# A change to a kernel

A Trainium2 kernel in raw Bass. Each change is traced through the code before it is run; then its result is given, and at the end why.

## The inputs

From the reference program:

~~~python
D_MODEL = 1024
BATCH = 1
SEQ = 256
DEPTH = 2
HEAD_DIM = 64
N_MIX_HEADS = D_MODEL // HEAD_DIM
CONV_WIDTH = D_MODEL // 4
CONV_GROUPS = CONV_WIDTH // HEAD_DIM
RET_HEADS = (N_MIX_HEADS - CONV_GROUPS) // 2
MOBA_HEADS = N_MIX_HEADS - CONV_GROUPS - RET_HEADS
RET_WIDTH = RET_HEADS * HEAD_DIM
MOBA_WIDTH = MOBA_HEADS * HEAD_DIM
IN_COLS = 4 * RET_WIDTH + 3 * MOBA_WIDTH + 3 * CONV_WIDTH
CONV_K = 3
RET_CHUNK = 128
MOBA_BLOCK = 256
MOBA_TOPK = 3
MOBA_Q_CHUNK = 16
REL_BUCKETS = 32
REL_MAX_DIST = 128
ROPE_BASE = 10000.0
D_FF = 256 * ((8 * D_MODEL // 3 + 255) // 256)
DN_ALPHA = (2.0 * DEPTH) ** 0.25
DN_BETA = (8.0 * DEPTH) ** -0.25
LN_EPS = 1e-5
F32 = jnp.float32
CTX_LEN = 256
GRID_W = 64
N_Q_HEADS = 8
N_KV_HEADS = 2
GQA_GROUP = N_Q_HEADS // N_KV_HEADS
Q_WIDTH = N_Q_HEADS * HEAD_DIM
KV_WIDTH = N_KV_HEADS * HEAD_DIM
CONV_WIDTH_2 = D_MODEL - Q_WIDTH
CONV_KERNEL = 31
IN_COLS_2 = Q_WIDTH + 2 * KV_WIDTH + 2 * CONV_WIDTH_2
Q_BLOCK = 128
def setup_inputs(seed=0):
    out = dict(first_inputs(seed))
    for name, value in second_inputs(seed + 1).items():
        if name != "x":
            out[name + "_2"] = value
    return out
def setup_inputs(seed=0):
    import zlib
    import numpy as np
    out = dict(_drawn_inputs(seed))
    spreads = {}
    factors = {'rel_bias': 3.522,
     'q_gain_2': 8.0,
     'k_gain_2': 8.0,
     'conv_b_2': 3.861,
     'ln_g_2': 4.602,
     'ln_b_2': 5.14,
     'beta_attn_2': 5.265,
     'beta_conv_2': 5.383,
     'final_g_2': 2.825}
    for name, (base, spread) in spreads.items():
        noise = np.random.default_rng([zlib.crc32(name.encode()), seed]).standard_normal(out[name].shape)
        drawn = base * np.exp(spread * noise) if base else spread * noise
        out[name] = __import__('jax').numpy.asarray(drawn.astype(out[name].dtype))
    for name, factor in factors.items():
        out[name] = (out[name] * factor).astype(out[name].dtype)
    return out
~~~

## The kernel

This version passes the check below. Parts that the changes do not touch are left out, as marked.

~~~python
from collections import namedtuple
from contextlib import ExitStack
import concourse.bass as bass
import numpy as np
from concourse import mybir
F32 = mybir.dt.float32
I32 = mybir.dt.int32
U32 = mybir.dt.uint32
ALU = mybir.AluOpType
ACT = mybir.ActivationFunctionType
AX = mybir.AxisListType.X
P = 128
D = 1024
S = 256
TT = S // P
DK = D // P
L = 2
# ... lines 18 to 27 left out
QH, KVH = 8, 2
QW, KVW = QH * HD, KVH * HD
# ... lines 30 to 35 left out
PICKS = EH * TOPK
# ... lines 37 to 39 left out
RING = 8
MORE_ROWS = 3
BESIDE = RING + TT + MORE_ROWS
# ... lines 43 to 64 left out
    done, before, plan = [0] * on_vector, None, []
    for n, groups in parts:
# ... lines 67 to 76 left out
LEFT = 26
LEFT_FIRST, LEFT_SECOND = 5, 8
def left_slot(i):
    return i if i < RING else 2 + (i - RING) % (RING - 2)
FRESH = len(SLOT_FROM_TO) - BESIDE
ROWS_LANDED = [len(range(i, L * 2 * PICKS - LEFT, BESIDE)) + sum(left_slot(j) == i for j in range(LEFT)) for i in range(BESIDE)]
FOUND = [(0, 0, 1), (0, 1, 2)] + [(t, 2 * q, 2 * q + 2) for t in range(TT) for q in range(4) if t + q]
UPS = 3
# ... lines 85 to 93 stand in the diff
C_COS1, C_SIN1 = C_IOTA + 16, C_IOTA + 16 + TT * 32
C_COS2, C_SIN2 = C_SIN1 + TT * 32, C_SIN1 + 2 * TT * 32
C_END = C_SIN2 + TT * 32
PER_LAYER = ("inputs_loaded rows_loaded late_rows_loaded stored groups_done dve_step silu_ready gates_loaded stat_ready "
             "root_ready norm_ready xT_ready cols_ready proj_ready conv_in_ready rot_ready qkT_ready max_ready probs_ready "
             "probsT_ready ret_ready conv_ready conv_read pad_ready diag_ready act_in_ready act_out_ready merged_ready "
# ... lines 100 to 110 left out
    def of(self, *name):
        return self.at[name]
class Banks:
    def __init__(self, pe, banks):
        self.pe, self.banks, self.i, self.read_out = pe, banks, 0, {}
    def take(self, sem, value):
        b = self.banks[self.i % len(self.banks)]
        self.i += 1
        self.hold(b, sem, value)
# ... lines 120 to 124 left out
        self.banks, self.i = [x for x in self.in_turn() if x != b], 0
    def put_back(self, b):
        self.banks, self.i = [b] + self.in_turn(), 0
    def hold(self, b, sem, value):
        if b in self.read_out:
            self.pe.wait_ge(*self.read_out[b])
        self.read_out[b] = (sem, value)
# ... lines 132 to 145 left out
def program(nc, A, out):
    with ExitStack() as ctx:
        named = {}
        def sem(name):
            return ctx.enter_context(nc.semaphore(name))
# ... lines 151 to 154 left out
        mod_stored = [sem(f"mod_stored{i}") for i in range(2)]
        row_landed = [sem(f"row_landed{i}") for i in range(BESIDE)]
        pair_landed = [sem(f"pair_landed{i}") for i in range(FRESH)]
        first_loaded = [sem(f"first_loaded{i}") for i in range(WS)]
        raw_loaded = sem("raw_loaded")
        small_loaded = sem("small_loaded")
        gains_loaded = sem("gains_loaded")
        x_loaded = sem("x_loaded")
        cleared = sem("cleared")
        consts_loaded = sem("consts_loaded")
        mod_read = sem("mod_read")
        mod_loaded = [sem(f"mod_loaded{i}") for i in range(3)]
        mod_bias_loaded = sem("mod_bias_loaded")
        keys_loaded = sem("keys_loaded")
        up_loaded = [sem(f"up_loaded{i}") for i in range(UPS)]
        down_loaded = [sem(f"down_loaded{i}") for i in range(2)]
# ... lines 171 to 176 stand in the diff
        out_stored = sem("out_stored")
        def layer_signals(which):
            return Signals(weights_loaded=[sem(f"weights_loaded{i}_{which}") for i in range(WS)],
                           **{name: sem(f"{name}_{which}") for name in PER_LAYER})
        layers = [layer_signals(l) for l in range(L)]
# ... lines 182 to 197 left out
        X = sbuf("X", [P, TT, D])
        W = sbuf("W", [P, WS, WCOL])
        XT = sbuf("XT", [P, DK, S])
        CT = sbuf("CT", [P, DK, S])
        ROWS = sbuf("ROWS", [P, RING, D])
        MORE = sbuf("MORE", [P, MORE_ROWS, D])
# ... lines 204 to 213 left out
        XF = X[:].rearrange("p t d -> p (t d)")
        MODB = XF[0:1, 0:D]
# ... lines 216 to 219 left out
        KV = sbuf("KV", [P, 2 * D])
# ... lines 221 to 224 left out
        x_dram = A["x"].rearrange("o (t p) d -> p (o t) d", p=P)
# ... lines 226 to 240 left out
        def transposes(pe, s, banks, groups, name, src, n_k, sem_, base, width=P):
# ... lines 242 to 261 left out
        def first_load(sp, c, layer):
            if layer < L:
                name, n = "w_in", 512
                sp.dma_start(wslot(c, DK, n), wview(name, layer, c * 512, n)).then_inc(first_loaded[c], 16)
            else:
                name, o, n = CHUNKS2[c]
                sp.dma_start(wslot(c, DK, n), wview(name, layer - L, o, n)).then_inc(first_loaded[c], 16)
# ... lines 269 to 284 left out
        def pair_slot(n):
            slot = ROW_AT[n].slot
            if slot == SLOT_MORE:
                return MORE[:, 0:2, :].rearrange("p r d -> p (r d)")
# ... lines 289 to 303 left out
        def beside_slot(l, n):
            i = (l * 2 * PICKS + n) % BESIDE
            return ROWS[:, i, :] if i < RING else ACC[:, i - RING, :] if i < RING + TT else MORE[:, i - RING - TT, :]
# ... lines 307 to 309 left out
        def left_in(engine, i):
            slot = left_slot(i)
            beside = (L * 2 * PICKS - LEFT - 1 - slot) // BESIDE + 1
            engine.wait_ge(row_landed[slot], 16 * (beside + (1 if i < RING else 2 + (i - RING) // (RING - 2))))
# ... lines 314 to 318 left out
        def mod_half(g):
            s0 = {LOWER: 0, UPPER: 2}[MOD_HOME[g]]
            return W[:, s0:s0 + 2, :].rearrange("p s n -> p (s n)").rearrange("p (j k n) -> p j k n", j=MODP, k=DK)
        def mod_piece(g, j):
            if MOD_HOME[g] in PIECES:
# ... lines 324 to 334 stand in the diff
            l, i = divmod(g, MODS_N)
            n = P * D * D // P
            return A["w_mod_2"][l, i * n:(i + 1) * n].rearrange("(p j k n) -> p j k n", p=P, j=MODP, k=DK)
        def mod_load_piece(sp, g, j):
            sp.dma_start(mod_piece(g, j), mod_src(g)[:, j]).then_inc(mod_landed(g), 16)
        def mod_load(sp, g):
            if MOD_HOME[g] in PIECES:
                for j in range(MODP):
                    mod_load_piece(sp, g, j)
            else:
                sp.dma_start(mod_half(g), mod_src(g)).then_inc(mod_landed(g), 16)
        def mod_bias(sp, g):
            l, i = divmod(g, MODS_N)
            sp.dma_start(mod_bias_row(g), A["b_mod_2"][l:l + 1, i * D:(i + 1) * D]).then_inc(mod_bias_loaded, 16)
        def mod_pe(pe, s, banks, groups, g):
            pe.wait_ge(mod_landed(g), 16 * sum(MODP if MOD_HOME[i] in PIECES else 1 for i in range(g + 1) if mod_landed(i) is mod_landed(g)))
            pe.wait_ge(mod_bias_loaded, 16 * max(g + 1, MOD_SETUP))
# ... lines 352 to 361 left out
            ins.then_inc(s.groups_done, groups.mark("mod", g))
            groups.at["mod", g, "bank"] = b
        def mod_act(act, s, groups, g):
            act.wait_ge(s.groups_done, groups.of("mod", g))
            if g >= 2:
                act.wait_ge(mod_stored[g % 2], 32 * (g // 2))
            nc.scalar.copy(mod_rows_of(g), PS[:, groups.at["mod", g, "bank"], 0:MODW]).then_inc(mod_read, 1)
            act.wait_ge(mod_read, g + 1)
            l, i = divmod(g, MODS_N)
# ... lines 371 to 373 left out
        def mod_stored_to(engine, g):
            engine.wait_ge(mod_stored[0], 32 * (g // 2 + 1))
            if g:
                engine.wait_ge(mod_stored[1], 32 * ((g + 1) // 2))
# ... lines 378 to 381 left out
        def stream_buffers(ph, latent):
            B = {}
            B["KTC"] = KV[:, 0:L * KVH * S].rearrange("p (l h s) -> p l h s", l=L, h=KVH)
            B["VC"] = KV[:, L * KVH * S:KV_WORDS].rearrange("p (l t n) -> p l t n", l=L, t=TT)
            B["QR"] = sbuf("QR", [P, TT, QW + 2 * KVW], at=ph)
            B["T1"] = PROD[:, 0:TT * 320].rearrange("p (t n) -> p t n", t=TT)
            B["QKT"] = sbuf("QKT", [P, 2 * D], at=ph)
            B["QT"] = B["QKT"][:, 0:D].rearrange("p (k s) -> p k s", k=QH // 2)
            B["KT"] = B["QKT"][:, D:2 * D].rearrange("p (h s) -> p h s", h=KVH)
# ... lines 391 to 393 left out
            B["SUM"] = sbuf("SUM", [P, 2, TT * QH], at=ph)
            B["NMAX"] = sbuf("NMAX", [P, TT * QH], at=ph)
# ... lines 396 to 401 left out
            B["ROW"] = [ACC[:, 0, :], ACC[:, 1, :], sbuf("ROW", [P, D], at=ph)[:]]
            AR = ROWS[:].rearrange("p k d -> p (k d)")
            B["U"] = AR[:, 0:2048].rearrange("p (j s) -> p j s", j=8)
            B["PAD"] = AR[:, 2048:2048 + 4 * (S + 2 * HALO)].rearrange("p (j s) -> p j s", j=4)
            B["PR"] = AR[:, 4096:5120].rearrange("p (i n) -> p i n", i=2)
            B["PT"] = AR[:, 5120:6144].rearrange("p (i n) -> p i n", i=2)
            B["T2"] = AR[:, 4096:4736].rearrange("p (t n) -> p t n", t=TT)
            B["Y"] = AR[:, 6144:7168].rearrange("p (t n) -> p t n", t=TT)
            B["O"] = AR[:, 7168:8192].rearrange("p (t n) -> p t n", t=TT)
            B["SC"] = [AR[:, 0:2048], AR[:, 2048:4096]]
            B["QPT"] = AR[:, 6144:8192].rearrange("p (t h s) -> p t h s", t=TT, h=EH)
            B["CAND"] = B["HOT"] = B["QR"][:].rearrange("p t n -> p (t n)")[:, 1024:1280] if latent else AR[:, 4096:6144]
            B["KPT"] = B["QR"][:].rearrange("p t n -> p (t n)")[:, 0:1024].rearrange("p (h k) -> p h k", h=EH)
            B["KEYS"] = B["PROJ2"][:, 0:1024]
            if latent:
                B["EARLY"] = {SLOT_ROWS: AR[:, 2 * D:4 * D], SLOT_G: G[:, 0:2 * D], SLOT_PROJ: B["PROJ2"][:, 0:2 * D],
                              SLOT_KV: KV[:, 0:2 * D], SLOT_QKT: B["QKT"][:], SLOT_PROBS: AR[:, 4 * D:6 * D]}
# ... lines 419 to 426 left out
        HEADS = [[(0, 2), (2, 4), (4, 8)], [(0, 4), (4, 8)]]
        HEADS2 = [[(0, 1), (1, 2), (2, 4), (4, 6), (6, 8)], [(0, 2), (2, 4), (4, 6), (6, 8)]]
# ... lines 429 to 436 stand in the diff
            for j in range(CW2 // P):
                nc.tensor.transpose(PS[:, b, j * 34:j * 34 + 34], COLR[:, j * P:(j + 1) * P], ident[0:34, 0:34])
# ... lines 439 to 451 left out
        def stream_pe_in(pe, s, banks, groups, B, beside=None, first=0, turned=0):
            for i, (c, t) in enumerate(PROJ2_ORDER):
# ... lines 454 to 461 left out
                matmul_rows(pe, b, (0, n), lambda k: XT[:, k, t * P:(t + 1) * P],
# ... lines 463 to 467 left out
            for i, j in enumerate(U_ORDER):
# ... lines 469 to 474 left out
                matmul_rows(pe, b, (0, S), lambda k: wslot(c, DK, 512)[:, k, (j % 4) * P:(j % 4 + 1) * P],
                            lambda k: XT[:, k, :], DK).then_inc(s.groups_done, groups.mark("u", j))
                groups.at["u", j, "bank"] = b
            if beside:
                beside(banks, 0)
            pe.wait_ge(s.qkT_ready, 3)
        def context_mixer_pe(pe, s, banks, groups, B, beside):
            n = TT * QH
            nk, nb = S, S // P
            def score(i):
                t, h = divmod(i, QH)
                q0 = HD * (h % 2)
                b = banks.take(s.probs_ready, i + 1)
                nc.tensor.matmul(PS[:, b, 0:nk], B["QT"][q0:q0 + HD, h // 2, t * P:(t + 1) * P],
                                 B["KT"][q0:q0 + HD, h // (QH // KVH), 0:nk], start=True, stop=True
                                 ).then_inc(s.groups_done, groups.mark("score", i))
                groups.at["score", i, "bank"] = b
# ... lines 492 to 498 left out
            def sum_values(j):
                t, h = divmod(j, QH)
                pe.wait_ge(s.probsT_ready, j + 1)
                kv = h // (QH // KVH)
# ... lines 503 to 506 left out
            def product(name, sem, t):
                k0 = {"o": 0, "y": 4}[name]
                for c in range(2):
                    if name == "o" and t == 0:
                        weights_in(pe, s, 4 + c, 1)
                    b = banks.take(sem, t * 2 + c + 1)
# ... lines 513 to 515 left out
            for i in range(0, n + 2, 2):
                if i < n:
                    score(i)
                    score(i + 1)
                if i in MOD_STEPS:
                    beside(banks, 1 + MOD_STEPS.index(i))
# ... lines 522 to 526 left out
            pe.wait_ge(s.conv_ready, 1)
# ... lines 528 to 532 left out
                groups.at["convT", t, "bank"] = b
            pe.wait_ge(s.merged_ready, 1)
            transposes(pe, s, banks, groups, "oT", lambda t, k: B["O"][:, t, k * P:(k + 1) * P], 4, s.catT_ready, 0)
# ... lines 536 to 541 stand in the diff
                for h in range(4):
                    o = (g * 4 + h) * P
                    ins = nc.tensor.transpose(PS[:, b, h * P:(h + 1) * P], B["KEYS"][:, o:o + P], ident)
# ... lines 545 to 552 left out
            for t in range(TT):
# ... lines 554 to 557 left out
                if t == 0:
                    beside(banks, MOD_BETWEEN)
        def peer_pe(pe, s, banks, groups, B, heads, first=0):
# ... lines 561 to 569 left out
            def queries(t, u, within=None):
# ... lines 571 to 575 left out
                for h in range(h0, h1):
# ... lines 577 to 579 left out
                    ins = matmul_rows(pe, b, ((h - h0) * P, (h - h0 + 1) * P), lambda k: wslot(2 + j, DK, 512)[:, k, i * P:(i + 1) * P],
                                      lambda k: XT[:, k, t * P:(t + 1) * P], DK)
# ... lines 582 to 600 left out
        def latent_mixer_pe(pe, s, banks, groups, B, first):
            nb = 2 * S // P
            turn_h, queries, key_scores = peer_pe(pe, s, banks, groups, B, HEADS2, first)
            def score(i):
                t, h = divmod(i, QH)
                q0 = HD * (h % 2)
                b = banks.take(s.probs_ready, i + 1)
                nc.tensor.matmul(PS[:, b, 0:2 * S], B["QT"][q0:q0 + HD, h // 2, t * P:(t + 1) * P],
                                 B["KT"][q0:q0 + HD, h // (QH // KVH), 0:2 * S], start=True, stop=True
                                 ).then_inc(s.groups_done, groups.mark("score", i))
                groups.at["score", i, "bank"] = b
# ... lines 612 to 626 left out
            def sum_values(j):
                t, h = divmod(j, QH)
                pe.wait_ge(s.probsT_ready, j + 1)
                kv = h // (QH // KVH)
# ... lines 631 to 646 left out
            def product(name, t, c, sem, value):
# ... lines 648 to 651 left out
                b = banks.take(sem, value)
# ... lines 653 to 675 left out
            pe.wait_ge(s.conv_ready, 2)
# ... lines 677 to 726 left out
        def stream_sp(sp, s, groups, B, l, who, beside=None, first=0, left=False, before=None):
# ... lines 728 to 733 left out
            def gates():
                for i in range(3):
                    sp.dma_start(B["ROW"][i], m[:, (2 + i) * D:(3 + i) * D].to_broadcast([P, D])).then_inc(s.gates_loaded, 16)
# ... lines 737 to 739 left out
            if beside:
                beside(late_chunk, gates)
# ... lines 742 to 759 left out
        def stream_act_turn(act, s, groups, B, t):
            act.wait_ge(s.cols_ready, 1)
            for j in range(2):
                act.wait_ge(s.groups_done, groups.of("xT", t, j))
                for k in range(4 * j, 4 * j + 4):
                    ins = nc.scalar.activation(XT[:, k, t * P:(t + 1) * P], PS[:, groups.at["xT", t, j, "bank"], k % 4 * P:(k % 4 + 1) * P],
# ... lines 766 to 775 left out
        def stream_act_in(act, s, groups, B, nk, beside=None, left=False, turned=0, rooted=0):
# ... lines 777 to 783 left out
            def queries_turned():
                for j in range(3):
# ... lines 786 to 789 left out
                    else:
                        nc.scalar.copy(B["KT"][:, :, nk - S:nk], PS[:, b, :].rearrange("p (k s) -> p k s", k=KVH)
# ... lines 792 to 802 left out
            if beside:
                beside(0)
        def context_mixer_act(act, s, groups, B, beside):
            bank = bank_for(act, s, groups)
            n, nk = TT * QH, S
# ... lines 808 to 814 left out
            def exps(i):
# ... lines 816 to 818 left out
                nc.scalar.activation(B["PR"][:, i % 2, 0:nk], PS[:, groups.at["score", i, "bank"], 0:nk], ACT.Exp,
# ... lines 820 to 826 left out
            for i in range(0, n + 2, 2):
                if i in MOD_STEPS:
                    beside(1 + MOD_STEPS.index(i))
# ... lines 830 to 844 left out
                    nc.scalar.activation(H[:, t, c * 512:(c + 1) * 512], PS[:, b, :], ACT.Copy, scale=ri[:, 0, t:t + 1]).then_inc(s.y_read, 1)
            for g in range(2):
                b = bank("keys", g)
# ... lines 848 to 853 stand in the diff
            for t in range(TT):
                h_turned(t)
                if t == 0:
# ... lines 857 to 860 left out
                if t == 0:
                    beside(MOD_BETWEEN)
        def peer_act(act, s, groups, B, heads):
            bank = bank_for(act, s, groups)
            def h_turned(t):
                for j in range(2):
                    b = bank("hT", t, j)
                    nc.scalar.copy(XT[:, 4 * j:4 * j + 4, t * P:(t + 1) * P], PS[:, b, :].rearrange("p (k s) -> p k s", k=4)
# ... lines 869 to 885 left out
        def latent_mixer_act(act, s, groups, B, left, first_softmax):
# ... lines 887 to 889 left out
            def exps(i):
# ... lines 891 to 893 left out
                nc.scalar.activation(B["PR"][:, i % 2, 0:nk], PS[:, groups.at["score", i, "bank"], 0:nk], ACT.Exp,
# ... lines 895 to 915 left out
            for i in range(0, QH + 2, 2):
# ... lines 917 to 919 left out
                if i < QH:
# ... lines 921 to 923 left out
            nc.scalar.activation(B["U"][:, 3, :], PS[:, 5, 0:S], ACT.Identity, bias=B["COLC"][:, 3, TAPS2:TAPS2 + 1]).then_inc(s.conv_ready, 1)
# ... lines 925 to 951 left out
            for i in range(QH, TT * QH + 2, 2):
                if i == QH + 4:
                    first_softmax()
                if i > QH:
                    probs_turned(i - 2)
                    probs_turned(i - 1)
                if i < TT * QH:
# ... lines 959 to 983 left out
        def stream_pool(pool, s, groups, B, left=False):
            if left:
                for i in range(LEFT):
                    if i >= RING:
                        pool.wait_ge(left_used, i - RING + 3)
# ... lines 989 to 1042 left out
        def stream_dve_in(dve, s, link, norms, groups, B, SRC, l, latent, stage, left=False, turned=0):
# ... lines 1044 to 1090 left out
            if latent:
                for h in range(KVH):
                    nc.vector.tensor_copy(B["KT"][:, h, 0:S], B["KTC"][:].rearrange("p l h s -> p (l h) s")[:, bass.ds(l * KVH + h, 1), :].rearrange("p o s -> p (o s)"))
                link(nc.vector.tensor_copy(B["V"][:, 0:TT, :], B["VC"][:].rearrange("p l t n -> p l (t n)")[:, bass.ds(l, 1), :].rearrange("p o n -> p (o n)").rearrange("p (t n) -> p t n", t=TT)))
            dve.sem_inc(s.rot_ready, 1)
        def conv_for(dve, s, link, B):
# ... lines 1097 to 1111 left out
            def taps_done():
                dve.wait_ge(s.dve_step, link.count.value())
                dve.sem_inc(s.conv_ready, 1)
            return pad, taps, taps_done
        def context_mixer_dve(dve, s, link, norms, groups, B, SRC):
            statistic, inverse, inverse_root, sum_squares = norms
            pad, taps, taps_done = conv_for(dve, s, link, B)
            n, nk = TT * QH, S
# ... lines 1120 to 1123 left out
            for i in range(n):
                dve.wait_ge(s.groups_done, groups.of("score", i))
                nc.vector.tensor_reduce(B["NMAX"][:, i:i + 1], PS[:, groups.at["score", i, "bank"], 0:nk], AX, ALU.max,
                                        negate=True).then_inc(s.max_ready, 1)
                if i % 2:
                    taps(CONTEXT_TAPS[3 + i // 2])
# ... lines 1130 to 1136 stand in the diff
                link(nc.vector.bn_stats(B["BN"][:, t, 0:6], PS[:, groups.at["convT", t, "bank"], :]))
                link(nc.vector.bn_aggr(B["BN"][:, t, 6:8], B["BN"][:, t, 0:6]))
            statistic(nc.vector.tensor_copy(st[:, 1, 0:TT], B["BN"][:, :, 7]))
            dve.wait_ge(s.groups_done, groups.of("pv", n - 1))
            link(nc.vector.reciprocal(B["SUM"][:, 1, :], B["SUM"][:, 0, :]))
            for t in range(TT):
                ins = nc.vector.tensor_tensor(B["O"][:, t, :].rearrange("p (h d) -> p h d", h=QH),
                                              PS[:, 6 + t, :].rearrange("p (h d) -> p h d", h=QH),
                                              B["SUM"][:, 1, t * QH:(t + 1) * QH].rearrange("p (h o) -> p h o", o=1).to_broadcast([P, QH, HD]), ALU.mult)
# ... lines 1146 to 1160 left out
            link(nc.vector.tensor_scalar(B["ROW"][2], B["ROW"][2], 1.0, None, ALU.add))
            for t in range(TT):
# ... lines 1163 to 1169 left out
                link(nc.vector.tensor_tensor(H[:, t, :], H[:, t, :], B["ROW"][0], ALU.mult))
# ... lines 1171 to 1173 left out
                link(nc.vector.scalar_tensor_tensor(H[:, t, :], SRC[:, t, :], r[:, 0:1], B["ROW"][2], ALU.mult, ALU.mult))
                nc.vector.tensor_tensor(H[:, t, :], H[:, t, :], B["ROW"][1], ALU.add).then_inc(s.h_ready, 1)
        def latent_mixer_dve(dve, s, link, norms, groups, B, SRC):
            statistic, inverse, _, _ = norms
            pad, taps, taps_done = conv_for(dve, s, link, B)
            def maximum(i):
                dve.wait_ge(s.groups_done, groups.of("score", i))
                nc.vector.tensor_reduce(B["NMAX"][:, i:i + 1], PS[:, groups.at["score", i, "bank"], 0:2 * S], AX, ALU.max,
# ... lines 1182 to 1195 left out
            def merge_heads(t):
                dve.wait_ge(s.groups_done, groups.of("pv", t * QH + QH - 1))
                link(nc.vector.reciprocal(B["SUM"][:, 1, t * QH:(t + 1) * QH], B["SUM"][:, 0, t * QH:(t + 1) * QH]))
                nc.vector.tensor_tensor(B["O"][:, t, :].rearrange("p (h d) -> p h d", h=QH),
                                        PS[:, 6 + t, :].rearrange("p (h d) -> p h d", h=QH),
                                        B["SUM"][:, 1, t * QH:(t + 1) * QH].rearrange("p (h o) -> p h o", o=1).to_broadcast([P, QH, HD]), ALU.mult
# ... lines 1202 to 1212 left out
            def scaled_h(t, i):
                r = inverse(i, 1)
                link(nc.vector.scalar_tensor_tensor(H[:, t, :], SRC[:, t, :], r[:, 0:1], B["ROW"][2], ALU.mult, ALU.mult))
            def shifted_h(t):
                nc.vector.tensor_tensor(H[:, t, :], H[:, t, :], B["ROW"][1], ALU.add).then_inc(s.h_ready, 1)
# ... lines 1218 to 1223 left out
            for i in range(0, QH, 2):
# ... lines 1225 to 1239 left out
            link(nc.vector.tensor_scalar(B["ROW"][2], B["ROW"][2], 1.0, None, ALU.add))
# ... lines 1241 to 1245 left out
            link(nc.vector.tensor_tensor(H[:, 0, :], H[:, 0, :], B["ROW"][0], ALU.mult))
# ... lines 1247 to 1261 left out
                link(nc.vector.scalar_tensor_tensor(H[:, 1, :], H[:, 1, :], ri[:, 0, 1:2], B["ROW"][0], ALU.mult, ALU.mult))
# ... lines 1263 to 1389 left out
        with ExitStack() as ph:
            BC = stream_buffers(ph, False)
            CX = sbuf("CX", [P, TT, D], at=ph)
            of_context = Groups()
            AR = ROWS[:].rearrange("p k d -> p (k d)")
# ... lines 1395 to 1401 stand in the diff
            REL = BC["TV"][:].rearrange("p g k -> p (g k)")[0:REL_BUCKETS + 1, 0:MOBA_H]
            BUCK = EIF[0:REL_BUCKETS + 1, 0:2 * S - 1]
            RELT = VF[0:MOBA_H, 0:2 * S - 1]
# ... lines 1405 to 1411 stand in the diff
                pe.wait_ge(s.silu_ready, 1)
                b = banks.take(s.cols_ready, 1)
                nc.tensor.transpose(PS[:, b, 0:16], SCS, ident[0:16, 0:16]).then_inc(s.groups_done, groups.mark("sc"))
# ... lines 1415 to 1421 left out
                for g in range(MOD_SETUP):
# ... lines 1423 to 1435 left out
            def bias_act(act):
# ... lines 1437 to 1441 left out
                act.dma_start(bias_dram[:, 0:5 * NB], AR[:, 6 * D:6 * D + 5 * NB]).then_inc(s.stored, 16)
                act.dma_start(bias_dram[:, 5 * NB:6 * NB], HANK[5]).then_inc(s.stored, 16)
            def setup_sp(sp):
# ... lines 1445 to 1448 left out
                for g in range(MOD_SETUP):
                    mod_bias(sp, g)
                sp.dma_start(CX[:], ctx_dram).then_inc(ctx_loaded, 16)
                for g in range(MOD_SETUP):
                    mod_load(sp, g)
                small_rows(sp, 0)
                for c in range(WS):
                    first_load(sp, c, L)
                sp.wait_ge(s.groups_done, of_setup.of("mod", MOD_SETUP - 1))
                mod_bias(sp, MOD_SETUP)
                mod_load(sp, MOD_SETUP)
            def setup_act(act):
# ... lines 1461 to 1471 left out
                for g in range(MOD_SETUP):
# ... lines 1473 to 1484 left out
            def context_pe_cols(pe, banks):
                s, groups = layers[1], of_context
# ... lines 1487 to 1493 left out
                for g in range(MOD_SETUP):
# ... lines 1495 to 1500 left out
            def context_dve_cols(dve):
                s, groups = layers[1], of_context
                dve.wait_ge(s.groups_done, groups.of("modT"))
                for g in range(MOD_SETUP):
                    src = PS[:, groups.at["modT", "bank"], 2 * g * P:2 * (g + 1) * P].rearrange("p (h j w) -> p h j w", h=2, j=MODP)[:, :, :, 1]
                    dst = BC["MODC"][:, 8 * g:8 * g + 8].rearrange("p (j h) -> p h j", h=2)
                    nc.vector.tensor_scalar(dst, src, float(g), None, ALU.add)
                nc.vector.tensor_copy(BC["COLC"][:].rearrange("p j n -> p (j n)"), PS[:, groups.at["cols", "bank"], 0:136]).then_inc(s.cols_ready, 1)
            def context_pe(pe):
                s, groups = layers[1], of_context
                banks = Banks(pe, [0, 1, 2, 3, 4, 5])
                setup_pe(pe, banks)
                for t in range(TT):
                    stream_pe_turn(pe, s, banks, groups, BC, t)
                context_pe_cols(pe, banks)
                def beside(banks, i):
# ... lines 1517 to 1523 stand in the diff
            def context_sp(sp):
                s, groups = layers[1], of_context
                setup_sp(sp)
                def beside(late_chunk, gates):
                    sp.wait_ge(s.groups_done, groups.of("proj", 1, 1))
                    mod_load(sp, 4)
                    sp.wait_ge(s.groups_done, groups.of("u", 7))
# ... lines 1531 to 1536 stand in the diff
                    late_chunk(7)
                    sp.wait_ge(s.groups_done, groups.of("mod", 4))
# ... lines 1539 to 1587 stand in the diff
                def beside(i):
                    mod_act(act, s, groups, MOD_SETUP + i)
                setup_act(act)
# ... lines 1591 to 1597 stand in the diff
                for t in range(TT):
                    softmax_act(act, s, BC, t, 0, EH, 1 + t + 1)
                mod_stored_to(act, L * MODS_N - 1)
            def context_dve(dve):
                s, groups = layers[1], of_context
# ... lines 1603 to 1610 left out
                for t in range(TT):
                    stream_dve_norm(dve, s, norms, BC, CX, t)
                context_dve_cols(dve)
                dve.wait_ge(layers[0].stored, 16)
                stream_dve_in(dve, s, link, norms, groups, BC, CX, 0, False, 0, turned=TT)
                context_mixer_dve(dve, s, link, norms, groups, BC, CX)
                search_keys, search_pairs, softmax_tail = search_for(dve, s, link, BC, HEADS, False, 1)
# ... lines 1618 to 1623 left out
        with ExitStack() as ph:
# ... lines 1625 to 1637 left out
            RT = XT
# ... lines 1639 to 1670 left out
            def first_pe(pe):
                for l in range(L):
                    s, groups = layers[l], of_first[l]
                    banks = Banks(pe, [0, 1, 2, 3])
                    if l == 0:
# ... lines 1676 to 1678 left out
                        pe.wait_ge(x_loaded, 16)
# ... lines 1680 to 1685 left out
                    for i, (c, t) in enumerate(PROJ_ORDER):
                        n = PROJ_CH[c][1]
                        if i in TURNS:
# ... lines 1689 to 1691 left out
                            for j in range(2):
                                b = banks.take(s.xT_ready, u * 2 + j + 1)
                                for k in range(4):
                                    o = (4 * j + k) * P
                                    ins = nc.tensor.transpose(PS[:, b, k * P:(k + 1) * P], X[:, u, o:o + P], ident)
# ... lines 1697 to 1707 left out
                    for j in range(6):
# ... lines 1709 to 1713 left out
                        matmul_rows(pe, b, (0, S), lambda k: wslot(c % WS, DK, n)[:, k, (j % 4) * P:(j % 4 + 1) * P],
                                    lambda k: XT[:, k, :], DK).then_inc(s.groups_done, groups.mark("u", j))
# ... lines 1716 to 1772 left out
                    pe.wait_ge(s.conv_ready, 1)
# ... lines 1774 to 1967 left out
            def first_dve(dve):
# ... lines 1969 to 1971 left out
                for l in range(L):
# ... lines 1973 to 2022 left out
                    nc.vector.tensor_tensor(CT[:, 6:8, :], CT[:, 6:8, :], CONV[:, 0:2, :], ALU.mult).then_inc(s.conv_ready, 1)
# ... lines 2024 to 2076 left out
                    def norm(t, halves, i, rows):
# ... lines 2078 to 2083 left out
                        for n in range(2):
                            ins = nc.vector.tensor_scalar(X[:, t, n * 512:(n + 1) * 512], halves(n), BN[:, t, 12:13],
# ... lines 2086 to 2088 left out
                        link(nc.vector.tensor_tensor(X[:, t, :], X[:, t, :], PROJ[:, 0, rows:rows + D], ALU.mult))
                        nc.vector.tensor_tensor(X[:, t, :], X[:, t, :], PROJ[:, 1, rows:rows + D], ALU.add).then_inc(s.h_ready, 1)
                    dve.wait_ge(s.late_rows_loaded, 32)
                    for t in range(TT):
                        for c in range(2):
                            dve.wait_ge(s.groups_done, groups.of("mix", c, t))
                            cols = slice(c * 512, (c + 1) * 512)
                            nc.vector.scalar_tensor_tensor(X[:, t, cols], X[:, t, cols], ALPHA, PS[:, groups.at["mix", c, t, "bank"], :],
                                                           ALU.mult, ALU.add).then_inc(s.mix_read, 1)
                        dve.wait_ge(s.mix_read, 2 * t + 2)
                        norm(t, lambda n: X[:, t, n * 512:(n + 1) * 512], 1 + t, 0)
# ... lines 2100 to 2147 left out
            def first_pool(pool):
                for l in range(L):
                    fetches = 2 * PICKS - (LEFT if l else 0)
                    for n in range(fetches):
                        if l == 0 and n == 2:
                            pool.wait_ge(raw_loaded, 16 * 2)
                            pool.wait_ge(layers[1].groups_done, of_context.of("mod", L * MODS_N - 1))
# ... lines 2155 to 2162 stand in the diff
                                pool.wait_ge(layers[0].stored, 16)
                            clear_layer(pool, 1 - l)
                        if l * 2 * PICKS + n >= BESIDE:
# ... lines 2166 to 2170 left out
        AR = ROWS[:].rearrange("p k d -> p (k d)")
        KX = AR[:, 0:2 * D].rearrange("p (t d) -> p t d", t=TT)
        KS = AR[:, 2 * D:4 * D].rearrange("p (t d) -> p t d", t=TT)
        KGATE = AR[:, 4 * D:5 * D]
        KVS = AR[:, 5 * D:5 * D + TT * 2 * KVW].rearrange("p (t n) -> p t n", t=TT)
        KD = AR[:, 6 * D:6 * D + TT * 2 * KVW].rearrange("p (t h c d) -> p t h c d", t=TT, h=KVH, c=2)
# ... lines 2177 to 2185 left out
        def keys_pe_proj(pe, s, banks, groups):
            pe.wait_ge(s.xT_ready, 12)
            for t in range(TT):
                b = banks.take(s.proj_ready, 4 + t + 1)
                matmul_rows(pe, b, (0, 2 * KVW), lambda k: XT[:, k, t * P:(t + 1) * P], lambda k: KW[:, k, :], DK).then_inc(
# ... lines 2191 to 2205 left out
        def keys_act_rows(act, s, groups, B):
            act.wait_ge(s.cols_ready, 2)
            for j in range(DK // 2):
                act.wait_ge(s.groups_done, groups.of("kxT", j))
                for k in range(2):
                    ins = nc.scalar.activation(XT[:, 2 * j + k, :], PS[:, groups.at["kxT", j, "bank"], k * S:(k + 1) * S], ACT.Identity,
# ... lines 2212 to 2217 left out
        def keys_act_turn(act, s, groups, B):
            act.wait_ge(s.groups_done, groups.of("kT", 0))
            nc.scalar.copy(B["KTC"][:, 1], PS[:, groups.at["kT", 0, "bank"], :].rearrange("p (k s) -> p k s", k=KVH)).then_inc(s.qkT_ready, 1)
# ... lines 2221 to 2262 left out
        with ExitStack() as ph:
# ... lines 2264 to 2315 left out
            def latent_sp(sp):
                for l in range(L):
# ... lines 2318 to 2326 left out
                    sp.dma_start(B["ROW"][2], mod_dram[l][0:1, 5 * D:6 * D].to_broadcast([P, D])).then_inc(s.rows_loaded, 16)
# ... lines 2328 to 2337 left out
                for t in range(TT):
                    sp.wait_ge(final_ready, t + 1)
                    sp.dma_start(out_dram[:, t, :], X[:, t, :]).then_inc(out_stored, 16)
# ... lines 2341 to 2399 left out
            def latent_dve(dve):
                def final(t):
# ... lines 2402 to 2404 left out
                    nc.vector.scalar_tensor_tensor(X[:, t, :], X[:, t, :], r[:, 0:1], FG[:], ALU.mult, ALU.mult).then_inc(final_ready, 1)
                for l in range(L):
# ... lines 2407 to 2414 left out
                    def onto_stream(t):
# ... lines 2416 to 2418 left out
                        link(nc.vector.tensor_tensor(ACC[:, t, :], sums, B["ROW"][2], ALU.mult))
                        nc.vector.tensor_tensor(X[:, t, :], X[:, t, :], ACC[:, t, :], ALU.add).then_inc(s.sums_added, 1)
# ... lines 2421 to 2548 left out
def chunked(given):
    w = {n: by_chunk(given[n], [512] * (given[n].shape[-1] // 512)) for n in ("w_out", "w_o_2", "peer_wq_2")}
    mod = given["w_mod_2"].reshape(L, DK, P, MODS_N, MODP, MODW)
# ... lines 2552 to 2580 left out
~~~

## The check

Each version is built for the chip and then run in the instruction-level simulator with its race detector on. The run must end, and the outputs must be finite and agree with the reference within bounds. A version can fail by a data race, a semaphore race, a deadlock, NaN or inf, wrong values, a read of memory that it has not written, or a refusal by the build. The simulator fills memory that was never written with NaN and refuses most reads of bytes that still belong to an earlier tile.

## Change 1, to the kernel above

~~~diff
--- before.py
+++ after.py
@@ -85,9 +85,9 @@
 WS = 4
 WCOL = 4096
 MODS_N, MODP, MODW = 6, 4, D // 4
-MOD_SETUP, MOD_BESIDE = 2, 6
-FRONT, SECOND, LOWER, UPPER, TAIL = range(5)
-MOD_HOME = [FRONT, SECOND, SECOND, UPPER, LOWER, LOWER, TAIL, LOWER, UPPER, TAIL, LOWER, UPPER]
+MOD_SETUP, MOD_IN_X, MOD_LAST = 2, 7, 8
+FRONT, SECOND, LOWER, UPPER, TAIL, SPARE = range(6)
+MOD_HOME = [FRONT, SECOND, SECOND, UPPER, LOWER, SECOND, SPARE, LOWER, TAIL, LOWER, UPPER, TAIL]
 PAIRED_ROWS = [(0, 4, TOPK), (4, TOPK, 4)]
 PAIRED = sum((a1 - a0) * nb for a0, a1, nb in PAIRED_ROWS)
 C_ID, C_FLIP, C_IOTA = 0, P, 2 * P
@@ -171,6 +171,7 @@
         left_used = sem("left_used")
         beside_used = sem("beside_used")
         ctx_loaded = sem("ctx_loaded")
+        context_kept = sem("context_kept")
         tables_loaded = sem("tables_loaded")
         final_loaded = sem("final_loaded")
         final_ready = sem("final_ready")
@@ -324,11 +325,11 @@
                 return PIECES[MOD_HOME[g]][j].rearrange("p (k n) -> p k n", k=DK)
             return mod_half(g)[:, j]
         def mod_landed(g):
-            return mod_loaded[{FRONT: 0, LOWER: 0, UPPER: 1, SECOND: 2, TAIL: 2}[MOD_HOME[g]]]
+            return mod_loaded[{FRONT: 0, SPARE: 0, LOWER: 0, UPPER: 1, SECOND: 2, TAIL: 2}[MOD_HOME[g]]]
         def mod_bias_row(g):
-            return BC["ROW"][2][0:1, :] if g == MOD_SETUP - 1 or g >= MOD_BESIDE else MODB
+            return BC["ROW"][2][0:1, :] if g == MOD_SETUP - 1 or g >= MOD_IN_X else MODB
         def mod_rows_of(g):
-            if g < MOD_BESIDE:
+            if g < MOD_IN_X:
                 return MODS[:, g % 2, :]
             return BC["V"][:].rearrange("p t n -> p (t n)")[:, (g % 2) * MODW:(g % 2 + 1) * MODW]
         def mod_src(g):
@@ -429,8 +430,8 @@
         def heads_up_to(heads, t, h):
             return sum(len(heads[i]) for i in range(t)) + sum(h0 < h for h0, _ in heads[t])
         CAT_ORDER = [("O", 0), ("Y", 0), ("Y", 1), ("O", 1)]
-        MOD_STEPS = (4, 10)
-        MOD_BETWEEN = 3
+        MOD_STEPS = (4, 10, 16)
+        MOD_BEHIND_O, MOD_BETWEEN = 4, 5
         def stream_pe_cols(pe, s, banks, groups, stage):
             pe.wait_ge(small_loaded, 16 * (5 * (stage + 1) - 1))
             b = banks.take(s.cols_ready, 1)
@@ -536,6 +537,7 @@
             pe.wait_ge(s.catT_ready, 2)
             for t in range(TT):
                 product("o", s.y_read, t)
+            beside(banks, MOD_BEHIND_O)
             pe.wait_ge(s.late_rows_loaded, 16 * 2)
             for g in range(2):
                 b = banks.take(s.keysT_ready, g + 1)
@@ -848,6 +850,7 @@
                 nc.scalar.copy(B["KPT"][:, 4 * g:4 * g + 4, :].rearrange("p h k -> p (h k)"), PS[:, b, :]
                                ).then_inc(s.keysT_ready, 1)
             columns_in("yT", 4, TAPS2 + 2)
+            beside(MOD_BEHIND_O)
             root(act, s, TT, 5, 1.0 / CW2, 1)
             root(act, s, 1, 6, 1.0 / D, 1)
             h_turned, queries_in, scores_in = peer_act(act, s, groups, B, HEADS)
@@ -1130,7 +1133,8 @@
             taps(CONTEXT_TAPS[3 + n // 2])
             taps_done()
             dve.wait_ge(s.qkT_ready, 3)
-            nc.vector.tensor_copy(B["KTC"][:, 0], B["KT"][:, :, 0:S])
+            dve.wait_ge(s.groups_done, groups.of("mod", 5))
+            nc.vector.tensor_copy(B["KTC"][:, 0], B["KT"][:, :, 0:S]).then_inc(context_kept, 1)
             nc.vector.tensor_copy(B["VC"][:, 0], B["V"][:, 0:TT, :])
             for t in range(TT):
                 dve.wait_ge(s.groups_done, groups.of("convT", t))
@@ -1395,7 +1399,8 @@
             ACCF, HF = (x[:].rearrange("p t d -> p (t d)") for x in (ACC, H))
             CTF, CXF = CT[:].rearrange("p k s -> p (k s)"), CX[:].rearrange("p t d -> p (t d)")
             PIECES = {FRONT: [AR[:, 0:2 * D], AR[:, 2 * D:4 * D], AR[:, 4 * D:6 * D], BC["QKT"][:]],
-                      SECOND: [AR[:, 6 * D:8 * D], HF, KV[:], ACCF], TAIL: [CTF, BC["QKT"][:], ACCF, CXF]}
+                      SECOND: [AR[:, 6 * D:8 * D], HF, KV[:], ACCF], TAIL: [CTF, BC["QKT"][:], ACCF, CXF],
+                      SPARE: [MORE[:, 0:2, :].rearrange("p r d -> p (r d)"), XT[:].rearrange("p k s -> p (k s)"), BC["QKT"][:], AR[:, 2 * D:4 * D]]}
             VF, EIF = (BC[name][:].rearrange("p t n -> p (t n)") for name in ("V", "EI"))
             SCR = BC["BV"][:].rearrange("p h k -> p (h k)")[0:16, :]
             SCS = BC["TF"][:].rearrange("p g k -> p (g k)")[0:16, 0:P]
@@ -1405,7 +1410,7 @@
             NB = 3 * P
             HANK = [AR[:, 6 * D + h * NB:6 * D + (h + 1) * NB] for h in range(5)] + [BC["PROJ2"][:, D:D + NB]]
             of_setup = Groups()
-            BIAS_BEHIND = 8
+            BIAS_BEHIND = 9
             def setup_pe(pe, banks):
                 s, groups = layers[0], of_setup
                 pe.wait_ge(consts_loaded, 16)
@@ -1517,7 +1522,7 @@
                     mod_pe(pe, s, banks, groups, MOD_SETUP + i)
                 stream_pe_in(pe, s, banks, groups, BC, beside, first=1, turned=TT)
                 context_mixer_pe(pe, s, banks, groups, BC, beside)
-                for g in range(MOD_BESIDE, L * MODS_N):
+                for g in range(MOD_LAST, L * MODS_N):
                     mod_pe(pe, s, banks, groups, g)
                     if g == BIAS_BEHIND:
                         bias_pe(pe, banks)
@@ -1531,6 +1536,7 @@
                     mod_load(sp, 3)
                     sp.wait_ge(s.groups_done, groups.of("mod", 2))
                     mod_bias(sp, 3)
+                    mod_load(sp, 5)
                     sp.wait_ge(s.groups_done, groups.of("mod", 3))
                     mod_bias(sp, 4)
                     late_chunk(6)
@@ -1539,49 +1545,52 @@
                     mod_bias(sp, 5)
                     late_chunk(4)
                     late_chunk(5)
+                    sp.wait_ge(s.groups_done, groups.of("mod", 5))
+                    mod_bias(sp, 6)
+                    for j in range(2):
+                        mod_load_piece(sp, 6, j)
+                    sp.wait_ge(s.conv_ready, 1)
+                    mod_load_piece(sp, 6, 3)
+                    sp.wait_ge(context_kept, 1)
+                    mod_load_piece(sp, 6, 2)
                     mod_stored_to(sp, 4)
                     gates()
                 stream_sp(sp, s, groups, BC, 0, 1, beside, first=1)
                 sp.wait_ge(s.groups_done, groups.of("y", 1, TT - 1))
-                mod_load(sp, 5)
+                mod_load(sp, 7)
                 for j in range(2):
-                    mod_load_piece(sp, 6, j)
+                    mod_load_piece(sp, 8, j)
                 sp.wait_ge(s.merged_ready, 1 + TT)
                 sp.dma_start(cx_dram, CXF).then_inc(s.stored, 16)
                 sp.wait_ge(s.h_ready, TT)
-                mod_load_piece(sp, 6, 2)
+                mod_bias(sp, 7)
+                mod_load_piece(sp, 8, 2)
                 sp.wait_ge(s.stored, 16)
-                mod_load_piece(sp, 6, 3)
-                sp.wait_ge(s.groups_done, groups.of("mod", 5))
-                mod_bias(sp, 6)
-                mod_load(sp, 7)
+                mod_load_piece(sp, 8, 3)
+                sp.wait_ge(s.groups_done, groups.of("mod", 7))
+                mod_bias(sp, 8)
+                mod_load(sp, 9)
+                mod_stored_to(sp, 6)
+                sp.dma_start(X[:], x_dram).then_inc(x_loaded, 16)
                 sp.wait_ge(s.groups_done, groups.of("pq", TT - 1, 1))
-                mod_load(sp, 8)
-                mod_stored_to(sp, 5)
-                sp.dma_start(X[:], x_dram).then_inc(x_loaded, 16)
+                mod_load(sp, 10)
                 sp.wait_ge(s.groups_done, groups.of("ps", TT - 1, 1, 1))
                 sp.wait_ge(layers[0].stored, 16)
                 bias_sp(sp)
-                sp.wait_ge(s.groups_done, groups.of("mod", 6))
-                mod_bias(sp, 7)
-                mod_load(sp, 9)
-                sp.wait_ge(s.groups_done, groups.of("mod", 7))
-                mod_bias(sp, 8)
-                mod_load(sp, 10)
                 sp.wait_ge(s.groups_done, groups.of("mod", 8))
                 mod_bias(sp, 9)
                 mod_load(sp, 11)
                 sp.wait_ge(s.groups_done, groups.of("mod", 9))
                 mod_bias(sp, 10)
+                for c in (0, 1):
+                    first_load(sp, c, 0)
                 sp.wait_ge(s.groups_done, groups.of("mod", 10))
                 mod_bias(sp, 11)
-                for c in (0, 1):
+                for c in (2, 3):
                     first_load(sp, c, 0)
                 sp.wait_ge(layers[0].stored, 3 * 16)
                 raw_load(sp, 0)
                 sp.wait_ge(s.groups_done, groups.of("mod", 11))
-                for c in (2, 3):
-                    first_load(sp, c, 0)
                 mod_stored_to(sp, 11)
             def context_act(act):
                 s, groups = layers[1], of_context
@@ -1591,7 +1600,7 @@
                 stream_act_in(act, s, groups, BC, S, beside, rooted=TT)
                 act.wait_ge(consts_loaded, 16)
                 context_mixer_act(act, s, groups, BC, beside)
-                for g in range(MOD_BESIDE, L * MODS_N):
+                for g in range(MOD_LAST, L * MODS_N):
                     mod_act(act, s, groups, g)
                     if g == BIAS_BEHIND:
                         bias_act(act)
@@ -2155,8 +2164,6 @@
                             clear_layer(pool, 0)
                         if l == 0 and n in (0, 2):
                             pool.wait_ge(layers[1].picks_ready, 1 + n // 2)
-                        if l == 0 and n == RING:
-                            pool.wait_ge(layers[1].groups_done, of_context.of("mod", 9))
                         if n == PICKS + 40:
                             pool.wait_ge(layers[l].groups_done, of_first[l].of("mix", 1, TT - 1))
                             if l:
~~~

### Trace

Step 1. The hunks, in order.
- Constants: homes are now 0 FRONT; 1, 2, 5 SECOND; 3, 10 UPPER; 4, 7, 9 LOWER; 6 SPARE; 8, 11 TAIL. MOD_IN_X=7, MOD_LAST=8.
- New semaphore `context_kept`.
- `mod_landed`: SPARE counts on `mod_loaded[0]`. `mod_bias_row` and `mod_rows_of` switch away from X at 7.
- `MOD_STEPS` gains 16; `MOD_BEHIND_O`=4, `MOD_BETWEEN`=5.
- PE gets `beside(banks, MOD_BEHIND_O)` after the "o" products; ACT gets it after `columns_in("yT", ...)`.
- DVE waits for mod 5 before the KTC copy, which now increments `context_kept`.
- SPARE pieces: MORE rows 0 and 1, XT, QKT, AR[2D:4D].
- `BIAS_BEHIND` 9; tail loops start at 8.
- SP is reordered: mod 5 and 6 loads move early, the X load moves earlier, first_load is split differently.
- Pool loses the mod 9 wait at n == RING.

Step 2. Is each mod run exactly once, in order? `mod_pe(..., MOD_SETUP + i)` with i=0 gives 2. Steps 4, 10, 16 give i=1, 2, 3, so 3, 4, 5. Behind "o" gives 6, between gives 7, and the tail runs 8 to 11. With n=16, `range(0, n + 2, 2)` ends at 16, so the third step is reached on PE and ACT alike.

Step 3. Load counts.
- `mod_loaded[0]`: mod 0 needs 64, mod 4 80, mod 6 144, mod 7 160, mod 9 176.
- `mod_loaded[1]`: mod 3 16, mod 10 32.
- `mod_loaded[2]`: mod 1 64, mod 2 128, mod 5 192, mod 8 256, mod 11 320.

Can a later load fill an earlier count? Mod 7 is issued after group ("y", 1, TT-1), which follows mod 6 on PE. Mod 9 is issued after mod 7 is done, mod 8 after y and so after mod 5, and mod 11 after mod 8. Mod 6 is issued after mod 5 is done, and PE passed mod 4's wait before that. No full count can be met by a stranger's increments.

Step 4. Mod 5 into SECOND: AR[6D:8D], H, KV, ACC, issued after mod 2 has read the same pieces. Who else uses them before mod 5 is read?
- KV: the KTC and VC copies stand after `dve.wait_ge(s.groups_done, groups.of("mod", 5))`.
- ACC is ROW[0] and ROW[1]; `gates()` now stands behind SP's own mod 5 wait.
- Y and O lie in AR 6144:8192. The O writes come later in the DVE program than that wait.
- H: the printed ACT writes to it follow the "o" products, behind mod 5 on PE.

Scratch use inside the taps is in lines left out.

Step 5. Could mod 5 deadlock? DVE waits for it after all sixteen maxima and the taps. PE at i=16 needs landed 192 and bias 96. SP issues bias 5 after mod 4, at step 10. ACT calls `beside(3)` at the start of its trip 16, with exps 0 to 15 already issued. Nothing printed that PE needs for this bank comes from ACT work after mod 5: the earlier scores are held on `probs_ready` up to 16. No cycle appears.

Step 6. Mod 6 pieces.
- Piece 0 (MORE) and piece 1 (XT) go out after mod 5 is done. The proj and u reads of XT are earlier on PE. The next ACT writes to XT are in `h_turned(0)`, after ACT's `beside(MOD_BEHIND_O)`, which waits for group mod 6.
- Piece 3, AR 2048:4096, holds PAD (2048 to 3192) and follows `sp.wait_ge(s.conv_ready, 1)`, which `taps_done` raises only after `dve.wait_ge(s.dve_step, link.count.value())`. U occupies 0:2048 and PR starts at 4096, so neither overlaps.
- Piece 2, QKT, follows `context_kept`. The copy reading KT carries that increment, and the scores reading QT and KT precede mod 5 on PE.

QKT is next overwritten by mod 8 piece 1, after the last y product, which follows mod 6. No earlier context use of MORE is printed.

Step 7. Does placing mod 6 behind "o" on PE but behind yT on ACT make a bank cycle? After mod 6, PE takes two banks for keys. The yT transposes are in lines left out; at four 128-column blocks per row tile they fill two banks in all. That makes four further takes among six banks, so PE can reach what ACT's `columns_in` needs before reusing mod 6's bank. ACT then reaches `beside(4)` and `mod_read` becomes 7. SP's waits before that, `conv_ready` and `context_kept`, come from DVE work not depending on mod 6.

Step 8. Mod 7. Its bias goes to ROW[2], last read in the h computation; `mod_bias(sp, 7)` follows `sp.wait_ge(s.h_ready, TT)`. Can PE block h(1) by waiting there? DVE's h(1) needs the y reads, all before, and any root ACT issues for it; those lines after `h_turned(0)` are left out but stand ahead of ACT's `beside(MOD_BETWEEN)`.

Mod 7's result goes to V. The pv reads are done on PE. DVE's VC copy precedes the h instructions, and each VectorE queue is strict FIFO by the Trainium skill's page on PSUM, which speaks of issue; completion of that copy is further implied by the linked waits that follow it in the DVE program. `mod_act(7)` also waits for `mod_stored[1]` at 96, covering mods 1, 3 and 5.

Step 9. The X load. MODB and MODS now serve up to mod 6. `mod_stored_to(sp, 6)` waits for 32*4 and 32*3, so mod 6's bias was read and its rows stored. Mod 8 cannot inflate the first count, since `mod_act(8)` itself waits for 128. The load no longer follows "pq"; no printed context instruction touches X there. What lines 216 to 219 place in X beyond MODB is left out.

Step 10. W slots. Mod 7 overwrites slots 0 and 1 after y. Mod 9 follows mod 7. Mod 10 follows ("pq", TT-1, 1), the last reader of slots 2 and 3. first_load 0 and 1 follow mod 9, the last LOWER; 2 and 3 follow mod 10, the last UPPER.

Step 11. Mod 11 now lives in CT, QKT, ACC and CX rather than in W. It is issued after mod 8, the previous TAIL. Pool fetches from n=2 on wait for mod 11 through `of_context.of("mod", L * MODS_N - 1)`, so ACC slots at n=8 and 9, MORE, and ROWS slots 2 and up are protected; the removed mod 9 wait was implied. Fetches 0 and 1 write AR[0:2D], which mod 11 does not use.

`raw_load(sp, 0)` goes out after mod 10 but before mod 11 is done. If its destination overlapped CX or QKT, it would race. Its lines are left out.

Step 12. Bias behind mod 9. SP loads it after the "ps" groups, before waiting for mods 8 to 10, and `stored` at 48 is awaited only after mod 10. PE and ACT use the same constant, so their order matches. RELT shares V with the rows of mods 8 and 9.

Step 13. Weighing. The printed buffers, counts and waits agree, and no cycle was found. The riskiest new access is mod 5 landing over KV, ACC, H and AR[6D:8D] during the context attention, closed by the DVE wait on mod 5 and by gates standing behind SP's own wait. What stays open is unseen: raw_load's destination and scratch in the taps. Each would be a data race. The forecast is a pass.

Verdict before the run: it passes the check (chance of passing: 75 in 100).

### Result

The version passed the check. It also gave the right result on a Trainium2 chip.

## Why change 1 passed

A near version failed with a data race:

~~~text
RaceCondition: Single-core race (core 0)
WRITE(QKT) without proper synchronization with prior op READ(QKT) which is DVE instruction #176, but this WRITE is only synchronized with DVE instructions through #149. The current op is SDMA packets on HWDGE queue of SP (qSPDynamicHW) engines 0,1,2,3,4,5,6,7,8,9,10,11,12,13,14,15 (#47 on engine 0).
Prior Instruction I-12657 : DVE TensorCopy wait:S[groups_done_1]>=69 out=[dt.float32@KV_set:[[2048, 128], [1, 512]]] in=[dt.float32@QKT_set+1024:[[2048, 128], [512, 2], [1, 256]]] 
[cut]
~~~

From that version to this one:

~~~diff
--- before.py
+++ after.py
@@ -172,4 +172,5 @@
         beside_used = sem("beside_used")
         ctx_loaded = sem("ctx_loaded")
+        context_kept = sem("context_kept")
         tables_loaded = sem("tables_loaded")
         final_loaded = sem("final_loaded")
@@ -1134,5 +1135,5 @@
             dve.wait_ge(s.qkT_ready, 3)
             dve.wait_ge(s.groups_done, groups.of("mod", 5))
-            nc.vector.tensor_copy(B["KTC"][:, 0], B["KT"][:, :, 0:S])
+            nc.vector.tensor_copy(B["KTC"][:, 0], B["KT"][:, :, 0:S]).then_inc(context_kept, 1)
             nc.vector.tensor_copy(B["VC"][:, 0], B["V"][:, 0:TT, :])
             for t in range(TT):
@@ -1549,8 +1550,8 @@
                     for j in range(2):
                         mod_load_piece(sp, 6, j)
-                    sp.wait_ge(s.groups_done, groups.of("score", TT * QH - 1))
-                    mod_load_piece(sp, 6, 2)
                     sp.wait_ge(s.conv_ready, 1)
                     mod_load_piece(sp, 6, 3)
+                    sp.wait_ge(context_kept, 1)
+                    mod_load_piece(sp, 6, 2)
                     mod_stored_to(sp, 4)
                     gates()
~~~

The place where the near version broke is the reuse of `QKT` as piece 2 of mod 6. VectorE still reads `KT`, the upper half of `QKT`, in `nc.vector.tensor_copy(B["KTC"][:, 0], B["KT"][:, :, 0:S])`. This version puts `.then_inc(context_kept, 1)` on that copy, and SP issues `sp.wait_ge(context_kept, 1)` before `mod_load_piece(sp, 6, 2)`.

Right before piece 2 the near version waited for `groups.of("score", TT * QH - 1)`, a TensorE group like the mod 5 that SP had already waited for. That orders TensorE's reads of `QT` and `KT`, not the later VectorE copy. Its message names the pair: SDMA packets on SP's queue write `QKT`, while I-12657, DVE instruction #176, reads `QKT` and writes `KV`; the DMA was ordered with DVE only through #149. `conv_ready` could not have served either, because `taps_done()` stands before the copy in the DVE program.

The scores stay covered without the removed wait: the copy first waits for mod 5, which follows every score on TensorE.

The rule, from the message and code, is that a DMA into a reused buffer must be ordered behind every engine still reading it, here by a wait on that engine or through another engine's wait. The Trainium skill's PSUM page adds that an increment on an engine instruction fires on its completion.

The trace in hindsight. Step 6 decided it: it tied piece 2 to `context_kept` and carried the score reads through mod 5. The load counts of step 3 recount to 64, 80, 144, 160, 176; 16, 32; and 64, 128, 192, 256, 320, and the stores of step 9 to 128 and 96. Left-out lines carried part of step 4 (scratch in the taps), step 7 (the yT banks), step 8 (`link` and the roots), step 9 (what else lies in X) and step 11 (`raw_load`'s destination). The passing run settles these doubts for the simulator's schedule; the chip run gave the right result too. Step 13 named mod 5's pieces as the riskiest access; the near run shows `QKT` under mod 6 was exposed too.

To carry over. When a DMA prefetch is moved earlier into a buffer that several engines read, list each engine's last reader and check that a wait or an explicit drain on the issuing queue covers that reader's completion, directly or through another engine's wait, and not only the matmuls that read the same bytes.
